# A change to a kernel

A Trainium2 kernel in Tile. Each change is traced through the code before it is run; then its result is given, and at the end why.

## The inputs

From the reference program:

~~~python
D_MODEL = 1024
BATCH = 1
SEQ = 256
DEPTH = 2
N_A = DEPTH // 2
N_B = DEPTH - N_A
CONV_WIDTH = 31
N_HEADS = 8
HEAD_DIM = 64
V_DIM = 2 * HEAD_DIM
QK_WIDTH = 2 * N_HEADS * HEAD_DIM
V_WIDTH = N_HEADS * V_DIM
N_BUCKETS = 32
MAX_DISTANCE = 128
Q_BLOCK = 128
N_EXPERTS = 16
N_GROUPS = 4
EXPERTS_PER_GROUP = N_EXPERTS // N_GROUPS
TOP_K = 2
D_EXPERT = 512
ALPHA = (2.0 * DEPTH) ** 0.25
BETA = (8.0 * DEPTH) ** -0.25
LN_EPS = 1e-5
DEPTH_2 = 1
N_META = 16
SSD_HEAD_DIM = 64
SSD_INNER = D_MODEL
SSD_HEADS = SSD_INNER // SSD_HEAD_DIM
SSD_GROUPS = 2
SSD_STATE = 128
SSD_CONV = 4
CHUNK = 128
SB_HEAD_DIM = 64
SB_WIDTH = D_MODEL
SB_HEADS = SB_WIDTH // SB_HEAD_DIM
MIX_WIDTH = SSD_INNER + SB_WIDTH
D_FF = 256 * ((8 * D_MODEL // 3 + 255) // 256)
FFN_CONV = 3
EPS = 1e-6
XBC_WIDTH = SSD_INNER + 2 * SSD_GROUPS * SSD_STATE
OFF_Z = 0
OFF_XBC = OFF_Z + SSD_INNER
OFF_DT = OFF_XBC + XBC_WIDTH
OFF_Q = OFF_DT + SSD_HEADS
OFF_K = OFF_Q + SB_WIDTH
OFF_V = OFF_K + SB_WIDTH
def setup_inputs(seed=0):
    out = dict(first_inputs(seed))
    for name, value in second_inputs(seed + 1).items():
        if name != "x":
            out[name + "_2"] = value
    return out
def setup_inputs(seed=0):
    import zlib
    import numpy as np
    out = dict(_drawn_inputs(seed))
    spreads = {}
    factors = {'b_subln_g': 2.852, 'ssd_conv_b_2': 6.832, 'ffn_conv_b_2': 8.0}
    for name, (base, spread) in spreads.items():
        noise = np.random.default_rng([zlib.crc32(name.encode()), seed]).standard_normal(out[name].shape)
        drawn = base * np.exp(spread * noise) if base else spread * noise
        out[name] = __import__('jax').numpy.asarray(drawn.astype(out[name].dtype))
    for name, factor in factors.items():
        out[name] = (out[name] * factor).astype(out[name].dtype)
    return out
~~~

## The kernel

This version passes the check below. Parts that the changes do not touch are left out, as marked.

~~~python
import math
from contextlib import ExitStack
import ml_dtypes
import numpy as np
import concourse.bass as bass
import concourse.tile as tile
from concourse import mybir
F32 = mybir.dt.float32
FR = mybir.dt.float32r
BF16 = mybir.dt.bfloat16
I32 = mybir.dt.int32
AF = mybir.ActivationFunctionType
ALU = mybir.AluOpType
AX = mybir.AxisListType
P = 128
D = 1024
KT = D // P
T = 256
TB = T // P
DEPTH = 2
CW = 31
# ... lines 22 to 24 left out
NE = 16
NG = 4
EG = 4
DE = 512
CAP = 64
ALPHA = (2.0 * DEPTH) ** 0.25
# ... lines 31 to 33 left out
L = NMETA + T
SH = 16
EPS = 1e-6
DFF = 2816
FT = DFF // P
XT = 12
# ... lines 40 to 46 stand in the diff
POOL_LO = (4, 11)
DIAGS = 5
LO_DVE = 4
LO_BOTH = 4
XH_ACT = (1, 2, 3)
LAGS = (6, 2, 2)
M0 = NMETA - 2
NM = L - M0
# ... lines 55 to 61 stand in the diff
COL_AT = {}
for _g, _c in COLS.items():
    _n = 0
    for _name, _w in _c:
        COL_AT[_name] = (_g, _n)
        _n += _w
ROWS = [("b_pw2", D), ("mix_g0", D), ("mix_b0", D), ("ffn_g0", D), ("ffn_b0", D), ("mix_g1", D), ("mix_b1", D),
        ("ffn_post", D), ("router_b", NE), ("dt_bias", 16), ("a_log", 16), ("lam", 256)]
# ... lines 70 to 75 left out
def shape_constants():
    i = np.arange(P)
    tie = np.where(np.arange(4)[None, :] < np.arange(4)[:, None], 0.0, np.finfo(np.float32).tiny)
    last = np.ones((P, 3))
    last[:112, 2] = 0.0
    return {
        "m": {"ident": np.eye(P), "iota": np.broadcast_to(1 + np.arange(CAP), (P, CAP)), "tie": np.broadcast_to(tie.reshape(1, 16), (P, 16))},
        "mb": {"before": i[:, None] < i[None, :], "ones_b": np.ones((P, P))},
        "e": {"tri": i[:, None] <= i[None, :], "mean": np.full((P, P), 1.0 / D), "ntri": -(i[:, None] >= i[None, :]).astype(np.float32),
              "ones": np.ones((P, P)), "nones": -np.ones((P, P)), "last": last},
        "eb": {"ident_b": np.eye(P), "mgt": np.where(i[:, None] > i[None, :], NEG, 0.0), "mge": np.where(i[:, None] >= i[None, :], NEG, 0.0),
               "mge_last": np.where((i[:, None] >= i[None, 112:]) | (i[:, None] < 112), NEG, 0.0)},
    }
def bucket_onehot():
    m = np.arange(384)
    rel = 255 - m
    n = np.maximum(rel, 0)
    nf = np.maximum(n, 1).astype(np.float32)
    me = N_BUCKETS // 2
    large = me + (np.log(nf / np.float32(me)) / np.float32(math.log(MAX_DISTANCE / me)) * np.float32(N_BUCKETS - me)).astype(np.int32)
    large = np.minimum(large, N_BUCKETS - 1)
    b = np.where(n < me, n, large)
    oh = (b[None, :] == np.arange(N_BUCKETS)[:, None]) & (rel >= 0)[None, :]
    neg = np.where(rel >= 0, 0.0, NEG)[None, :]
    out = np.zeros((N_BUCKETS + 1, 384), np.float32)
# ... lines 101 to 104 left out
for _g, _c in shape_constants().items():
# ... lines 106 to 109 left out
    CST[_g] = np.concatenate([np.asarray(_v, np.float32) for _v in _c.values()], 1).astype(ml_dtypes.bfloat16 if _g.endswith("b") else np.float32)
def feat(v):
    v = np.asarray(v)
    return v.reshape(-1, P).T
def pack(I):
    g = {k: np.asarray(v) for k, v in I.items()}
# ... lines 116 to 118 left out
    a["xT"] = x.T.reshape(KT, P, T).transpose(1, 0, 2)
    c = {}
    c["b_pw1"] = feat(g["a_b_pw1"][0])
    c["w_dw"] = g["a_w_dw"][0].T.reshape(KT, P, CW).transpose(1, 0, 2).reshape(P, -1)
    c["b_dw"] = feat(g["a_b_dw"][0])
# ... lines 124 to 136 left out
    c["fb"] = feat(g["ffn_conv_b_2"][0])
    c["ssd_d"] = feat(np.repeat(g["ssd_d_2"][0], 64))
    for l in range(DEPTH):
        c[f"mix_g{l}"] = feat(g["ln_mix_g"][l])
        c[f"mix_b{l}"] = feat(g["ln_mix_b"][l])
# ... lines 142 to 147 stand in the diff
        a[f"cols_{k}"] = np.concatenate([c[n] for n, _ in v], 1)
    r = {"b_pw2": g["a_b_pw2"][0], "mix_g0": g["ln_mix_g"][0], "mix_b0": g["ln_mix_b"][0],
         "ffn_g0": g["ln_ffn_g"][0], "ffn_b0": g["ln_ffn_b"][0], "mix_g1": g["ln_mix_g"][1],
         "mix_b1": g["ln_mix_b"][1], "ffn_post": g["ffn_post_g_2"][0], "router_b": g["router_bias"],
         "dt_bias": g["ssd_dt_bias_2"][0], "a_log": g["ssd_a_log_2"][0], "lam": g["b_lambda"][0].reshape(-1)}
    a["rows"] = np.concatenate([r[n] for n, _ in ROWS])[None]
# ... lines 154 to 156 left out
    rb = np.ones((N_BUCKETS + 1, NH), np.float32)
# ... lines 158 to 160 left out
    def units_p(w, order):
        k = w.shape[0] // P
        v = w.reshape(k, P, w.shape[1] // P, P).transpose(2, 1, 0, 3)
        v = v[np.asarray(order)]
# ... lines 165 to 172 left out
    for l in range(DEPTH):
        us = []
        for p in range(NE // 2):
            for nm in ("moe_w_gate", "moe_w_up", "moe_w_down"):
                ua = [units_q(g[nm][l][2 * p + s]) for s in range(2)]
                for h in range(2):
                    us.append(ua[0][h])
                    us.append(ua[1][h])
        a[f"moe{l}"] = np.stack(us)
    order = [0, 4, 1, 5, 2, 6, 3, 7]
    a["wk"] = units_p(g["w_kv"][:, :D], order)
    a["wq"] = units_p(g["b_w_q"][0], order)
    a["wv"] = np.concatenate([units_q(g["w_kv"][:, D + 512 * h:D + 512 * (h + 1)]) for h in range(2)])
    a["wo"] = units_q(g["b_w_o"][0])
    w_in_t = np.concatenate([w_in[:, 1024:2560], w_in[:, 2576:], w_in[:, :1024]], 1)
# ... lines 188 to 192 left out
    a["wout"] = np.concatenate([units_p(wo2[D:], range(KT)), units_p(wo2[:D], range(KT))])
    a["wup"] = units_p(g["w_up_2"][0], [t for j in range(FT) for t in (j, FT + j)])
    a["wdown"] = units_q(g["w_down_2"][0])
    return {k: np.ascontiguousarray(v) for k, v in a.items()}
class Net:
    LAG = LAGS[0]
    def __init__(self, tc, I, out, dbg=None):
        self.tc = tc
        self.nc = tc.nc
        self.I = I
# ... lines 203 to 206 left out
        self.live = []
# ... lines 208 to 212 left out
        self.held = {}
# ... lines 214 to 219 left out
        self.held[name] = pool.tile(list(src.shape), BF16 if name[-1] == "b" else F32, name=name)
        dma(self.held[name], src)
    def col(self, name, j=0, n=1):
        g, at = COL_AT[name]
        return self.held[f"cols_{g}"][:, at + j:at + j + n]
    def cst(self, name):
        g, at, n = CST_AT[name]
        return self.held[f"cst_{g}"][:, at:at + n]
    def row(self, name, pool, tag, late=False):
        at, n = ROW_AT[name]
# ... lines 230 to 235 left out
    def bank(self, name):
        return self.ps.tile([P, 512], F32, tag="ps", name=name)
    def pool(self, ctx, name, bufs, side="right", **k):
        return ctx.enter_context(self.tc.tile_pool(name=name, bufs=bufs, side=side, reuse_waits="tile", **k))
    def order(self, phases):
        plan = []
        add = lambda nm, *ix: plan.extend((nm, i, s) for i in ix for s in range(2))
# ... lines 243 to 251 left out
        if "D" in phases:
# ... lines 253 to 261 left out
    def issue(self, ring):
# ... lines 263 to 265 left out
        t = self.rings[ring].tile([P, 1024], F32, tag="unit", name=f"u_{nm}_{i}_{s}")
        self.nc.sync.dma_start(t, self.I[nm][i][:, s * 1024:(s + 1) * 1024])
        self.issued += 1
        self.live.append((nm, i, s, t, ring))
# ... lines 270 to 282 left out
    def half(self, nm, i, s):
# ... lines 284 to 287 left out
        self.used.append(ring)
# ... lines 289 to 295 left out
    def preload(self, table):
        a = self.nc.scalar
        i = a.preload_act_table_set(table) if isinstance(table, str) else a.preload_act_table(table)
        self.tc.keep_in_program_order(i)
    def warm(self, n):
        pw = self.bank("warm")
        for _ in range(n):
            m = self.nc.tensor.matmul(pw, self.warm_b, self.warm_b[:, 0:1].to_broadcast([P, 512]), start=True, stop=True)
            self.tc.keep_in_program_order(m)
    def split_half(self, w, s, lo=None, pin=None):
# ... lines 306 to 313 left out
        eng = lo or (nc.gpsimd if self.n_half % 2 else nc.vector)
# ... lines 315 to 322 left out
        mm(ps, lh, rh, start=first, stop=False)
        mm(ps, lh, rl, start=False, stop=False)
        mm(ps, ll, rh, start=False, stop=last)
# ... lines 326 to 337 left out
    def rsqrt_wide(self, pm, y, n, name):
# ... lines 339 to 341 left out
        if name == "mix":
            nc.scalar.activation(y, pm, AF.Ln, bias=self.eps)
# ... lines 344 to 346 left out
        nc.scalar.activation(y, y, AF.Exp, scale=-0.5)
# ... lines 348 to 350 left out
    def rsqrt_act(self, v, shape, name):
# ... lines 352 to 355 left out
        self.rooted = nc.scalar.activation(y, y, AF.Exp, scale=-0.5)
# ... lines 357 to 360 left out
    def normalize(self, src, dst, name, table=None):
        nc = self.nc
        mv = self.tiny.tile([P, TB, 2], F32, tag="bnmv", name=f"mv_{name}")
        for tb in range(TB):
            st = self.tiny.tile([P, 2, 6], F32, tag="bnst", name=f"st_{name}{tb}")
            for i in range(2):
                nc.vector.bn_stats(st[:, i], src[tb][i])
            nc.vector.bn_aggr(mv[:, tb], st)
# ... lines 369 to 375 left out
        for tb in range(TB):
            c = slice(tb, tb + 1)
            nc.vector.tensor_scalar(dst[tb][:, :512], src[tb][0], mv[:, tb, 0:1], r[:, c], op0=ALU.subtract, op1=ALU.mult)
            self.scaled = nc.scalar.activation(dst[tb][:, 512:], src[tb][1], AF.Identity, bias=nmr[:, c], scale=r[:, c])
    def norm_rows(self, xs, name, table=None):
        self.normalize([[x[:, :512], x[:, 512:]] for x in xs], xs, name, table)
    def to_fm(self, src, evac, name):
        nc = self.nc
        for i in range(KT // 2):
            bank = self.bank(f"fm_{name}{i}").rearrange("p (j t) -> p j t", j=2)
            for tb in range(TB):
                for j in range(2):
                    nc.tensor.transpose(bank[:, j, tb * P:(tb + 1) * P], src[tb][:, (2 * i + j) * P:(2 * i + j + 1) * P], self.ident)
            for j in range(2):
                evac(2 * i + j, bank[:, j])
    def affine(self, eng, out, x, g, b):
        self.tc.keep_in_program_order(eng.tensor_tensor(out, x, g, ALU.mult))
        eng.tensor_tensor(out, out, b, ALU.add)
    def build(self, phases="ABCDE"):
        tc, nc = self.tc, self.nc
        self.order(phases)
        with ExitStack() as ctx:
# ... lines 398 to 404 left out
            self.preload(AF.Sigmoid)
# ... lines 406 to 435 left out
            if "D" in phases:
# ... lines 437 to 451 left out
    def inject(self, name):
        xs = [self.act.tile([P, D], F32, tag=f"xacc{tb}", name=f"inj_{name}{tb}") for tb in range(TB)]
        for tb in range(TB):
# ... lines 455 to 459 left out
    def first_loads(self, between=lambda: None):
        nc = self.nc
        if self.plan and self.plan[0][0] == "pw1":
            for q in range(4):
                nc.sync.dma_start(self.xT[:, 2 * q:2 * q + 2], self.I["xT"][:, 2 * q:2 * q + 2])
# ... lines 465 to 469 left out
        self.ident = self.cst("ident")
        self.rbias = self.row("router_b", self.const, "router_b")
    def rel_bias(self, pool):
# ... lines 473 to 480 left out
        nc.scalar.activation(vec, pv[:NH, :384], AF.Copy)
        self.vecd = self.dram.tile([NH, P, 384], F32, name="vecd")
        nc.scalar.dma_start(self.vecd, vec.unsqueeze(1).to_broadcast([NH, P, 384]))
    def open_a(self, late, early):
# ... lines 485 to 490 left out
        self.xT = self.pe1.tile([P, KT, T], F32, tag="big0", name="xT")
    def phase_a(self, late, early, c3):
        nc = self.nc
        a, a2, e1, e2, e4 = self.pl, self.pl2, self.pe1, self.pe2, self.pe4
        xT = self.xT
        PADW = CW - 1
        xh = a.tile([P, KT, T], FR, tag="ah", name="xh")
        xl = a.tile([P, KT, T], FR, tag="al", name="xl")
        hp = e1.tile([P, KT, PADW + T], F32, name="hp")
        nc.gpsimd.memset(hp[:, :, :PADW], 0.0)
        first = self.unit("pw1", 0)
        ws = None
        for q in range(4):
            s = slice(2 * q, 2 * q + 2)
            if q in XH_ACT:
                nc.scalar.activation(xh[:, s], xT[:, s], AF.Copy)
            else:
                nc.vector.tensor_copy(xh[:, s], xT[:, s])
            nc.vector.tensor_tensor(xl[:, s], xT[:, s], xh[:, s].bitcast(F32), ALU.subtract)
# ... lines 510 to 512 left out
        wc = lambda j, k: self.col("w_dw", j * CW + k)
        NPE = len(CONV_PE)
        hph = e1.tile([P, NPE, PADW + T], FR, name="hph")
        hpl = e1.tile([P, NPE, PADW + T], FR, name="hpl")
        wch = e1.tile([P, NPE * CW], FR, name="wch")
        wcl = e1.tile([P, NPE * CW], F32, name="wcl")
        taps = self.col("w_dw", CONV_PE[0] * CW, NPE * CW)
        nc.gpsimd.tensor_copy(wch, taps)
        nc.gpsimd.tensor_tensor(wcl, taps, wch.bitcast(F32), ALU.subtract)
        def diags():
            n = 0
            for i in range(NPE):
                for k in range(0, CW, TAPS):
                    t = e4.tile([P, 2, TAPS, P], FR, tag="dg", name=f"dg{i}_{k}")
                    at, m = i * CW + k, min(TAPS, CW - k)
                    for s, w in enumerate((wch.bitcast(F32), wcl)):
                        if n < DIAGS or n % 2:
                            for q in range(m):
                                d = nc.scalar.activation(t[:, s, q], self.ident, AF.Copy, scale=w[:, at + q:at + q + 1])
                                if n == 0 and s == 0 and q == 0:
                                    self.tc.keep_in_program_order(d)
                        else:
                            nc.gpsimd.tensor_tensor(t[:, s, :m], self.ident.unsqueeze(1).to_broadcast([P, m, P]),
                                                    w[:, at:at + m].unsqueeze(2).to_broadcast([P, m, P]), ALU.mult)
                    n += 1
                    yield t
        def split_h(j):
            i = CONV_PE.index(j)
            nc.scalar.activation(hph[:, i], hp[:, j], AF.Copy)
            nc.gpsimd.tensor_tensor(hpl[:, i], hp[:, j], hph[:, i].bitcast(F32), ALU.subtract)
        def conv(js):
            for j in js:
                nc.vector.tensor_scalar(y[:, j], hp[:, j, 0:T], wc(j, 0), self.col("b_dw", j), op0=ALU.mult, op1=ALU.add)
                for k in range(1, CW):
                    nc.vector.scalar_tensor_tensor(y[:, j], hp[:, j, k:k + T], wc(j, k), y[:, j], op0=ALU.mult, op1=ALU.add)
        dgs, dg = diags(), []
        res = [self.act.tile([P, D], F32, tag=f"xacc{tb}", name=f"res{tb}") for tb in range(TB)]
        n = [self.act.tile([P, D], F32, tag=f"x{tb}", name=f"n{tb}") for tb in range(TB)]
        for j in range(KT):
            w = first if j == 0 else self.unit("pw1", j)
            if j - 1 in CONV_PE:
                split_h(j - 1)
            pb = self.bank(f"pw1_{j}").rearrange("p (s t) -> p s t", s=2)
# ... lines 556 to 564 left out
            nc.scalar.activation(sg, pb[:, 0], AF.Sigmoid, bias=self.col("b_pw1", KT + j))
            nc.vector.scalar_tensor_tensor(hp[:, j, PADW:], pb[:, 1], self.col("b_pw1", j), sg, op0=ALU.add, op1=ALU.mult)
            if 2 <= j < 2 + DIAGS:
                dg.append(next(dgs))
        split_h(KT - 1)
        bp2 = self.row("b_pw2", self.yy, "yl", late=True)
        for tb in range(TB):
            self.load(res[tb], self.I["x"][tb * P:(tb + 1) * P])
        for i, j in enumerate(CONV_PE):
            pc = self.bank(f"cv{j}")[:, :T]
            for c in range(0, CW, TAPS):
                t = dg.pop(0) if dg else next(dgs)
                for k in range(c, min(c + TAPS, CW)):
                    s = slice(k, k + T)
                    self.mm3(pc, t[:, 0, k - c], t[:, 1, k - c], hph[:, i, s], hpl[:, i, s], k == 0, k == CW - 1)
            nc.scalar.activation(y[:, j], pc, AF.Identity, bias=self.col("b_dw", j))
# ... lines 581 to 583 left out
        conv([j for j in range(KT) if j not in CONV_PE])
        self.dump("convy", y)
        halves = []
        for tb in range(TB):
            halves.append([self.bank(f"ty{tb}{h}") for h in range(2)])
            for j in range(KT):
                nc.tensor.transpose(halves[tb][j // 4][:, j % 4 * P:(j % 4 + 1) * P], y[:, j, tb * P:(tb + 1) * P], self.ident)
# ... lines 591 to 595 left out
        sh = a.tile([P, KT, T], FR, tag="ah", name="sh")
        sl = a.tile([P, KT, T], FR, tag="al", name="sl")
        def evac(j, pt):
            s = a2.tile([P, T], F32, tag="sil", name=f"sil{j}")
            nc.scalar.activation(s, pt, AF.Silu, bias=self.col("a_b", j), scale=self.col("a_g", j))
            nc.vector.tensor_copy(sh[:, j], s)
            nc.vector.tensor_tensor(sl[:, j], s, sh[:, j].bitcast(F32), ALU.subtract)
        self.to_fm(n, evac, "s")
        for tb in range(TB):
            self.tc.keep_in_program_order(nc.vector.scalar_tensor_tensor(res[tb], res[tb], ALPHA, bp2, op0=ALU.mult, op1=ALU.add))
# ... lines 606 to 610 left out
        self.norm_rows(res, "l0", AF.Sigmoid)
        late.close()
        self.open_ring(c3, "ring4", RING4)
        return res
    def proj_q(self, nm, units, ah, al, done, pp=None, lo=None):
        pp = pp or [[self.bank(f"{nm}_{tb}{nh}") for nh in range(2)] for tb in range(TB)]
        k0 = 0
        for u in units:
# ... lines 619 to 623 left out
            for kk, tb, nh in steps:
# ... lines 625 to 629 left out
                s = slice(nh * 512, nh * 512 + 512)
                t = slice(tb * P, tb * P + P)
# ... lines 632 to 637 left out
    def moe(self, l, n, gname, bname, last_rings, rows):
        nc = self.nc
        with ExitStack() as ctx:
            b1 = self.pool(ctx, f"mb1_{l}", 1)
            b2 = self.pool(ctx, f"mb2_{l}", 2)
# ... lines 643 to 649 stand in the diff
            def evac(j, pt):
                d = x1T[j // 2][:, j % 2]
                if j // 2 % 2 == 0:
                    nc.vector.tensor_scalar(d, pt, self.col(gname, j), self.col(bname, j), op0=ALU.mult, op1=ALU.add)
                else:
# ... lines 655 to 676 stand in the diff
                for tb in range(TB):
                    i = nc.vector.tensor_tensor(st[:, tb], self.cst("iota").unsqueeze(1).to_broadcast([P, 2, CAP]),
                                                posm[:, tb, 2 * p:2 * p + 2].unsqueeze(2).to_broadcast([P, 2, CAP]), ALU.is_equal)
                    if p == 1:
                        self.after(i, self.upped)
                return st
            def gather(p, st):
                xe = b1.tile([P, KT, P], F32, tag="xe", name=f"xe{l}{p}")
                for h in range(2):
                    px = self.bank(f"px{l}{p}{h}").rearrange("p (k s) -> p k s", k=4)
# ... lines 687 to 707 stand in the diff
            def col2(ps, a, b, ra, rb, first, last):
                nc.tensor.matmul(ps[0:64], a, ra, start=first, stop=last)
                self.upped = nc.tensor.matmul(ps[64:128], b, rb, start=first, stop=last)
            def two_halves(i, s, k):
                return [self.half(f"moe{l}", i + e, s).rearrange("p (k n) -> p k n", k=k) for e in range(2)]
            def up(p, q, xe, name):
                ps = self.bank(f"{name}{l}{p}")
                for h in range(2):
                    for s in range(2):
                        wa, wb = two_halves(12 * p + 4 * q + 2 * h, s, 2)
                        for kk in range(2):
                            k = 4 * h + 2 * s + kk
                            col2(ps, xe[:, k, 0:64], xe[:, k, 64:128], wa[:, kk], wb[:, kk], k == 0, k == KT - 1)
                return ps
            def combine(yh, yl, sT, p, last=None, tbs=range(TB)):
                pin = (lambda ins: self.after(ins, self.upped)) if last and p < 7 else lambda ins: None
                for tb in tbs:
                    for nh in range(2):
                        pc = last[tb][nh] if last else self.bank(f"pc{l}{p}{tb}{nh}")
                        s = slice(nh * 512, nh * 512 + 512)
                        pin(nc.tensor.matmul(pc, sT[:, tb], yh[:, s], start=not last, stop=False))
# ... lines 729 to 742 stand in the diff
                eng.tensor_tensor(xl, xacc[tb], xh.bitcast(F32), ALU.subtract)
                return xh, xl
            def residual(tb, xh, xl):
                for nh in range(2):
                    s = slice(nh * 512, (nh + 1) * 512)
                    nc.tensor.matmul(sums[tb][nh], identr, xh[:, s], start=True, stop=False)
                    nc.tensor.matmul(sums[tb][nh], identr, xl[:, s], start=False, stop=False)
            for p in range(8):
                if p == 7:
                    parts = split(0, "x0", "x1", nc.gpsimd)
                pg = up(p, 0, xe, "pg")
                if p == 7:
                    sums = [[self.bank(f"sum{l}{tb}{nh}") for nh in range(2)] for tb in range(TB)]
# ... lines 756 to 761 stand in the diff
                nc.scalar.activation(h, pg, AF.Silu)
                if p == 7:
                    self.preload("natural_log_exp_and_others")
                nc.vector.tensor_tensor(h, h, pu, ALU.mult)
                sT, gc = slots(p, st)
                if p < 7:
                    st = select(p + 1)
                    xe = gather(p + 1, st)
                if sums:
                    combine(*prev, sums, [0])
                pt = self.bank(f"pht{l}{p}").rearrange("p (k s) -> p k s", k=4)
                for k in range(4):
                    nc.tensor.transpose(pt[:, k], h[:, k * P:(k + 1) * P], self.ident)
                hT = b1.tile([P, 4, P], F32, tag="h", name=f"hT{l}{p}")
                nc.scalar.activation(hT[:, 0:2], pt[:, 0:2], AF.Copy)
                nc.vector.tensor_copy(hT[:, 2:4], pt[:, 2:4])
# ... lines 778 to 780 left out
                for hh in range(2):
                    for kk in range(2):
                        wa, wb = two_halves(12 * p + 8 + 2 * hh, kk, 1)
                        k = 2 * hh + kk
                        for nh in range(2):
                            s = slice(nh * 512, nh * 512 + 512)
                            col2(py[nh], hT[:, k, 0:64], hT[:, k, 64:128], wa[:, 0, s], wb[:, 0, s], k == 0, k == 3)
                yh = self.yy.tile([P, D], FR, tag="yh", name=f"yh{l}{p}")
                yl = self.yy.tile([P, D], FR, tag="yl", name=f"yl{l}{p}")
                for nh in range(2):
                    s = slice(nh * 512, nh * 512 + 512)
                    nc.scalar.activation(yh[:, s], py[nh], AF.Copy, scale=gc)
                    nc.vector.scalar_tensor_tensor(yl[:, s], py[nh], gc, yh[:, s].bitcast(F32), op0=ALU.mult, op1=ALU.subtract)
                prev = (yh, yl, sT, p)
            combine(*prev, sums)
            if f"y{2 * l + 1}0" in self.dbg:
                for tb in range(TB):
                    t = self.act.tile([P, D], F32, tag=f"xacc{tb}", name=f"d_{l}{tb}")
# ... lines 799 to 802 left out
        return [self.act.tile([P, D], F32, tag=f"xacc{tb}", name=f"y_{l}{tb}") for tb in range(TB)], sums
    def rank(self, pool, v, n, name):
# ... lines 805 to 810 left out
        nc.vector.tensor_tensor(d, vi, vj, ALU.subtract)
# ... lines 812 to 815 left out
    def route(self, l, b1, aff):
        nc = self.nc
        t1 = lambda name, shape, dt=F32, tag=None: b1.tile(shape, dt, tag=tag or name, name=f"{name}{l}")
        sel = t1("sel", [P, TB * NG, EG])
        nc.vector.tensor_tensor(sel.rearrange("p (t g) e -> p t (g e)", t=TB), aff, self.rbias.unsqueeze(1).to_broadcast([P, TB, NE]), ALU.add)
        rk = self.rank(b1, sel, EG, f"e{l}")
        top = t1("top", [P, TB * NG, EG])
        nc.vector.scalar_tensor_tensor(sel, rk, 1.5, sel, op0=ALU.is_lt, op1=ALU.mult)
        gs = t1("gs", [P, TB, NG])
        nc.vector.tensor_reduce(gs.rearrange("p t g -> p (t g)"), sel, AX.X, ALU.add)
        nc.vector.tensor_scalar(top, rk, 1.5, None, op0=ALU.is_lt)
        rg = self.rank(b1, gs, NG, f"g{l}")
        mask = t1("mask", [P, TB, NE], tag="sel")
        maskb = t1("maskb", [P, TB, NE], BF16)
# ... lines 830 to 833 left out
        nc.tensor.matmul(pp[:, 0:16], self.cst("before"), maskb[:, 0], start=True, stop=True)
        nc.tensor.matmul(pp[:, 16:32], self.cst("ones_b"), maskb[:, 0], start=True, stop=False)
        nc.tensor.matmul(pp[:, 16:32], self.cst("before"), maskb[:, 1], start=False, stop=True)
# ... lines 837 to 840 left out
        nmax = t1("nmax", [P, 1], I32)
        nc.vector.tensor_copy(nmax, nmf)
        posm = t1("posm", [P, TB, NE])
        nc.vector.scalar_tensor_tensor(posm, pp[:, 0:32].rearrange("p (t e) -> p t e", t=TB), 1.0, mask, op0=ALU.add, op1=ALU.mult)
        self.warm(W["pos"][l])
        gates = t1("gates", [P, TB, NE])
        nc.vector.tensor_tensor(gates, aff, mask, ALU.mult)
        def weights(over):
            gsum = t1("gsum", [P, TB])
            w = t1("gov", [P, TB, NE], tag="top") if over else gates
            nc.vector.tensor_reduce(gsum, gates, AX.X, ALU.add)
            nc.vector.reciprocal(gsum, gsum)
            nc.vector.tensor_tensor(w, gates, gsum.unsqueeze(2).to_broadcast([P, TB, NE]), ALU.mult)
            if over:
# ... lines 855 to 861 stand in the diff
            w = self.yy.tile([P, D], F32, tag="yl", name="ovw")[:, :512]
            nc.sync.dma_start(w, units[bass.ds(p * 12 + i, 1), :, kk * 512:(kk + 1) * 512].rearrange("o p n -> p (o n)"))
            return w
        count = nc.values_load(nmax[0:1, 0:1], min_val=0, max_val=T)
        with tc.If(count > CAP):
            gov = weights(True)
            for tb in range(TB):
                xT = b1.tile([P, KT, P], F32, tag="xe", name="ovx")
# ... lines 870 to 877 stand in the diff
                        for q in range(2):
                            ps = self.bank(f"ov{q}")
                            for k in range(KT):
                                nc.tensor.matmul(ps, xT[:, k], chunk(p, 4 * q + 2 * (k // 4) + s, k % 4), start=k == 0, stop=k == KT - 1)
                            pq.append(ps)
                        hh = self.yy.tile([P, 2, DE], F32, tag="yh", name="ovh")
                        h, hT = hh[:, 0], hh[:, 1].rearrange("p (k s) -> p k s", k=4)
                        nc.scalar.activation(h, pq[0], AF.Silu)
                        nc.vector.tensor_tensor(h, h, pq[1], ALU.mult)
                        pt = self.bank("ovt").rearrange("p (k s) -> p k s", k=4)
                        for k in range(4):
                            nc.tensor.transpose(pt[:, k], h[:, k * P:(k + 1) * P], self.ident)
                        nc.vector.tensor_copy(hT, pt)
                        for nh in range(2):
                            ps = self.bank("ovy")
                            for k in range(4):
                                nc.tensor.matmul(ps, hT[:, k], chunk(p, 8 + 2 * (k // 2) + s, 2 * (k % 2) + nh), start=k == 0, stop=k == 3)
                            x = xacc[tb][:, nh * 512:(nh + 1) * 512]
                            nc.vector.scalar_tensor_tensor(x, ps, gov[:, tb, s:s + 1], x, op0=ALU.mult, op1=ALU.add)
                    sh = b1.tile([P, NE - 2], F32, tag="h", name="ovsh")
                    nc.vector.tensor_copy(sh, gov[:, tb, 2:])
                    nc.vector.tensor_copy(gov[:, tb, :NE - 2], sh)
    def attention(self, n, c3):
# ... lines 901 to 909 left out
        g_row = self.row("ffn_g0", self.yy, "yh")
        b_row = self.row("ffn_b0", self.yy, "yl")
        top = ExitStack()
        ex = self.pool(top, "pcx", 1)
        xh = ex.tile([P, KT, T], FR, name="cxh")
        xl = ex.tile([P, KT, T], FR, name="cxl")
        def evac(j, pt):
            t = e4.tile([P, 384], F32, tag="e", name=f"xt{j}")[:, :T]
            self.moved = nc.scalar.activation(t, pt, AF.Identity, bias=self.col("ffn_b0", j), scale=self.col("ffn_g0", j))
            nc.vector.tensor_copy(xh[:, j], t)
            (nc.gpsimd if j in (1, 3, 5) else nc.vector).tensor_tensor(xl[:, j], t, xh[:, j].bitcast(F32), ALU.subtract)
# ... lines 921 to 929 left out
        xacc = n
        def dense(nm, u, done):
# ... lines 932 to 942 left out
            if nm == "wk":
                done(slice(0, 2), pb)
        V = [e1.tile([P, D], F32, name=f"V{tb}") for tb in range(TB)]
        def values(nh):
            pp = [self.bank(f"wv{nh}{tb}") for tb in range(TB)]
            for u in range(2):
                w = self.unit("wv", 2 * nh + u)
                for s in range(2):
                    wh, wl = [t.rearrange("p (k m) -> p k m", k=2) for t in self.split_half(w, s)]
                    for kk in range(2):
                        k = 4 * u + 2 * s + kk
                        for tb in range(TB):
                            t = slice(tb * P, tb * P + P)
                            self.mm3(pp[tb], xh[:, k, t], xl[:, k, t], wh[:, kk], wl[:, kk], k == 0, k == KT - 1)
            for tb in range(TB):
                nc.scalar.activation(V[tb][:, nh * 512:(nh + 1) * 512], pp[tb], AF.Copy)
        def project(u):
            kq = []
            for nm in ("wk", "wq"):
                t = e2.tile([P, 2, T], F32, tag=nm, name=f"{nm}T{u}")
                dense(nm, u, lambda s, pb: nc.scalar.activation(t[:, s], pb, AF.Copy))
                kq.append(t)
            return kq
        def bias(u):
# ... lines 967 to 969 left out
        def scores(u, kt, qt):
            bt = bias(u)
            pbs = {}
            for b in range(2):
                for hh in range(2):
                    pbs[hh, b] = self.bank(f"sc{u}{hh}{b}")
                for q in range(2):
                    for hh in range(2):
                        r = slice(64 * hh, 64 * hh + 64)
# ... lines 979 to 986 left out
            for b in range(2):
                for hh in range(2):
# ... lines 989 to 995 left out
                    nc.scalar.activation(e[:, :256], e[:, :256], AF.Exp, bias=m[:, 0:1], accum_out=sms[hh][:, b, 0:1])
                    nc.scalar.activation(e[:, 256:], e[:, 256:], AF.Exp, bias=m[:, 1:2], accum_out=sms[hh][:, b, 1:2])
                    es[hh, b] = e
            for hh in range(2):
# ... lines 1000 to 1002 left out
                for i, s in enumerate((slice(0, 256), slice(256, 384))):
                    nc.vector.tensor_scalar(es[hh, 1][:, s], es[hh, 1][:, s], sm[:, 1, i:i + 1], None, op0=ALU.mult)
                    nc.vector.scalar_tensor_tensor(es[hh, 0][:, s], es[hh, 0][:, s], sm[:, 0, i:i + 1], es[hh, 1][:, s], op0=ALU.mult, op1=ALU.add)
                out.append(es[hh, 0])
            return out
        oh = ol = None
        def flipped(u, ps):
            pTs = []
            for hh in range(2):
                pt = self.bank(f"pT{u}{hh}")
                for i in range(3):
                    nc.tensor.transpose(pt[:, i * P:(i + 1) * P], ps[hh][:, i * P:(i + 1) * P], self.ident)
                pT = e2.tile([P, 384], F32, tag="pT", name=f"pTs{u}{hh}")
                nc.scalar.activation(pT, pt[:, :384], AF.Copy)
                pTs.append(pT)
            return pTs
        def attend(u, pTs):
            po = self.bank(f"av{u}").rearrange("p (q h d) -> p q h d", q=2, h=2)
            for hh in range(2):
                pT = pTs[hh]
                vs = slice((2 * u + hh) * P, (2 * u + hh + 1) * P)
# ... lines 1024 to 1036 left out
        def finish(u, o):
            pt = self.bank(f"oT{u}").rearrange("p (h t) -> p h t", h=2)
# ... lines 1039 to 1053 left out
        for tb in range(TB):
# ... lines 1055 to 1057 left out
        ol = a.tile([P, NH, T], FR, tag="col", name="col")
# ... lines 1059 to 1075 left out
        add = lambda tb, nh, pp: nc.vector.tensor_tensor(
            xacc[tb][:, nh * 512:(nh + 1) * 512], pp, xacc[tb][:, nh * 512:(nh + 1) * 512], ALU.add)
# ... lines 1078 to 1116 left out
    def mixer(self, ctx, n, hT, xih, xil, e1):
# ... lines 1118 to 1157 left out
        def dense(done, at=0, n=L, nm="win", rhs=None):
# ... lines 1159 to 1173 left out
        def conv(t, dst):
            def done(pb):
# ... lines 1176 to 1178 left out
                wc = lambda k: self.col("cw", t * 4 + k)
# ... lines 1180 to 1196 left out
        st = {}
# ... lines 1198 to 1246 left out
        def ssd_decay():
            pa = self.bank("pacs")
# ... lines 1249 to 1283 left out
        def xtrans(j):
            px = self.bank(f"pxs{j}")
# ... lines 1286 to 1307 left out
        tiles = [(8, BC[:, 0]), (9, BC[:, 1]), (10, BC[:, 2]), (11, BC[:, 3])] + [(t, xs[:, t]) for t in range(KT)]
# ... lines 1309 to 1424 left out
        def zraw(j):
            def done(pb):
                st["z", j] = s2.tile([P, 3 + L], F32, tag="raw", name=f"zf{j}")[:, :NM]
# ... lines 1428 to 1502 left out
    def ffn(self, hT, mixT, e1):
        nc = self.nc
        with ExitStack() as ctx:
# ... lines 1506 to 1510 left out
            g_row = self.row("ffn_post", f1, "g_row")
# ... lines 1512 to 1522 left out
            def squares():
                for j in range(KT):
# ... lines 1525 to 1528 left out
                    eng, a = (nc.vector, nc.gpsimd)[j % 2], sums[j % 2]
                    eng.tensor_copy(a, sq) if j < 2 else eng.tensor_tensor(a, a, sq, ALU.add)
            hm = [self.act.tile([P, D], F32, tag=f"x{tb}", name=f"hm{tb}") for tb in range(TB)]
            def back(tb, h):
                pt = self.bank(f"hm{tb}{h}")
# ... lines 1534 to 1550 left out
            def gate_up(j, ps):
# ... lines 1552 to 1556 left out
                wc = lambda k: self.col("fw", 3 * j + k)
# ... lines 1558 to 1623 left out
    I = {}
    for name, v in arrays.items():
        I[name] = nc.dram_tensor(f"in_{name}", v.shape, mybir.dt.from_np(v.dtype), kind="ExternalInput").ap()
# ... lines 1627 to 1631 left out
~~~

## The check

Each version is built for the chip and then run in the instruction-level simulator with its race detector on. The run must end, and the outputs must be finite and agree with the reference within bounds. A version can fail by a data race, a semaphore race, a deadlock, NaN or inf, wrong values, a read of memory that it has not written, or a refusal by the build. The simulator fills memory that was never written with NaN and refuses most reads of bytes that still belong to an earlier tile. Tile gives a tile its slot at its first write; tiles of one tag take their slots in the order in which the code first writes them, while other ready work may be reordered; a deadlock over slots is found when the kernel is built.

## Change 1, to the kernel above

~~~diff
--- before.py
+++ after.py
@@ -40,7 +40,7 @@
 NEG = -1e30
 RING2 = 16
 RING3 = (4, 8)
-RING4 = 8
+RING4 = 5
 W = dict(start=16, a=16, l0=16, lg=9, pos=(4, 6), f0=22, f1=22, l1=18, mix=20)
 CONV_PE = (5, 6, 7)
 TAPS = 4
@@ -55,7 +55,7 @@
 COLS = {
     "a": [("b_pw1", 16), ("w_dw", KT * CW), ("b_dw", KT), ("a_g", KT), ("a_b", KT)],
     "m": [("subln_g", 1), ("mix_g0", KT), ("mix_b0", KT), ("ffn_g0", KT), ("ffn_b0", KT), ("mix_g1", KT), ("mix_b1", KT),
-          ("router_w", KT * NE)],
+          ("router_w", KT * NE), ("groups", NE)],
     "e": [("fin_g", KT), ("fin_b", KT), ("mix_pre", KT), ("cw", XT * 4), ("cb", XT), ("ssd_g", KT), ("sb_g", KT), ("mix_post", KT),
           ("ffn_pre", KT), ("fw", FT * 3), ("fb", FT), ("ssd_d", KT), ("w_dt", KT * 16)],
 }
@@ -142,6 +142,7 @@
     c["ffn_g0"] = feat(g["ln_ffn_g"][0])
     c["ffn_b0"] = feat(g["ln_ffn_b"][0])
     c["router_w"] = g["router_w"].reshape(KT, P, NE).transpose(1, 0, 2).reshape(P, -1)
+    c["groups"] = (np.arange(P)[:, None] % 32 == np.arange(NE)[None, :]).astype(np.float32)
     w_in = g["w_in_2"][0]
     c["w_dt"] = w_in[:, 2560:2576].reshape(KT, P, 16).transpose(1, 0, 2).reshape(P, -1)
     for k, v in COLS.items():
@@ -643,7 +644,11 @@
             self.LAG = LAGS[1]
             self.retire = {r: f"moe{l}" for r in last_rings}
             xacc = n
-            x1 = [self.act.tile([P, D], F32, tag=f"x{tb}", name=f"x1_{l}{tb}") for tb in range(TB)]
+            xnh, xnl = [], []
+            for tb in range(TB):
+                xnh.append(self.act.tile([P, D], FR, tag=f"x{tb}", name=f"nh_{l}{tb}"))
+                xnl.append(b1.tile([P, D], FR, tag=f"nl{tb}", name=f"nl_{l}{tb}"))
+                nc.scalar.activation(xnh[tb], n[tb], AF.Copy)
             g_row, b_row = rows
             half = b1.tile([P, KT // 2, T], F32, tag="xe", name=f"x1T{l}")
             x1T = [half[:, 0:2], half[:, 2:4]] + [b1.tile([P, 2, T], F32, tag=t, name=f"x1T{l}{t}") for t in ("S", "sT")]
@@ -655,22 +660,21 @@
                     nc.scalar.activation(d, pt, AF.Identity, bias=self.col(bname, j), scale=self.col(gname, j))
             self.to_fm(n, evac, f"x1T{l}")
             lg = self.bank(f"lg{l}")
-            affT = b1.tile([NE, T], F32, tag="h", name=f"affT{l}")
-            rw = self.col("router_w", 0, KT * NE).rearrange("p (k e) -> p k e", k=KT)
             for k in range(KT):
-                nc.tensor.matmul(lg[:NE, :T], rw[:, k], x1T[k // 2][:, k % 2], start=k == 0, stop=k == KT - 1)
-            nc.scalar.activation(affT, lg[:NE, :T], AF.Sigmoid)
+                r = slice(32 * (k % 4), 32 * (k % 4) + 32)
+                nc.tensor.matmul(lg[r, :T], self.col("router_w", NE * k, 32), x1T[k // 2][:, k % 2], start=k < 4, stop=k >= 4)
+            lgs = b1.tile([P, T], F32, tag="h", name=f"lgs{l}")
+            nc.scalar.activation(lgs, lg[:, :T], AF.Copy)
             pa = self.bank(f"aff{l}")
             for tb in range(TB):
-                nc.tensor.transpose(pa[:, tb * NE:(tb + 1) * NE], affT[:, tb * P:(tb + 1) * P], self.ident[:NE, :NE])
-            aff = pa[:, :TB * NE].rearrange("p (t e) -> p t e", t=TB)
+                nc.tensor.matmul(pa[:, tb * NE:(tb + 1) * NE], lgs[:, tb * P:(tb + 1) * P], self.col("groups", 0, NE), start=True, stop=True)
+            aff = b1.tile([P, TB, NE], F32, name=f"affs{l}")
+            nc.scalar.activation(aff, pa[:, :TB * NE].rearrange("p (t e) -> p t e", t=TB), AF.Sigmoid)
             self.warm(W["lg"])
-            for tb, eng in enumerate((nc.vector, nc.gpsimd)):
-                self.affine(eng, x1[tb], n[tb], g_row, b_row)
             for tb in range(TB):
-                self.tc.keep_in_program_order(nc.scalar.activation(xacc[tb], x1[tb], AF.Copy, scale=ALPHA))
+                self.tc.keep_in_program_order(nc.vector.tensor_tensor(xnl[tb], n[tb], xnh[tb].bitcast(F32), ALU.subtract))
             posm, nmax, weights = self.route(l, b1, aff)
-            sts = b1.tile([P, 2, TB, 2, CAP], F32, tag="S", name=f"S{l}")
+            sts = b1.tile([P, 2, TB, 2, CAP], FR, tag="S", name=f"S{l}")
             sTs = b1.tile([P, 2, TB, P], FR, tag="sT", name=f"sT{l}")
             def select(p):
                 st = sts[:, p % 2]
@@ -687,21 +691,25 @@
                     for k in range(4):
                         c = slice((4 * h + k) * P, (4 * h + k + 1) * P)
                         for tb in range(TB):
-                            nc.tensor.matmul(px[:, k], x1[tb][:, c], st[:, tb].rearrange("p e s -> p (e s)"), start=tb == 0, stop=tb == TB - 1)
-                    if h:
-                        nc.scalar.activation(xe[:, 4 * h:4 * h + 4], px, AF.Copy)
-                    else:
-                        nc.vector.tensor_copy(xe[:, 4 * h:4 * h + 4], px)
+                            sel = st[:, tb].rearrange("p e s -> p (e s)")
+                            nc.tensor.matmul(px[:, k], xnh[tb][:, c], sel, start=tb == 0, stop=False)
+                            nc.tensor.matmul(px[:, k], xnl[tb][:, c], sel, start=False, stop=tb == TB - 1)
+                    for k in range(4):
+                        j = 4 * h + k
+                        if k % 2:
+                            nc.scalar.activation(xe[:, j], px[:, k], AF.Identity, bias=self.col(bname, j), scale=self.col(gname, j))
+                        else:
+                            nc.vector.tensor_scalar(xe[:, j], px[:, k], self.col(gname, j), self.col(bname, j), op0=ALU.mult, op1=ALU.add)
                 return xe
             def slots(p, st):
                 pt = self.bank(f"pst{l}{p}")
                 sT = sTs[:, p % 2]
                 gc = b2.tile([P, 1], F32, tag="gc", name=f"gc{l}{p}")
                 for tb in range(TB):
-                    nc.tensor.transpose(pt[:, tb * P:(tb + 1) * P], st[:, tb].rearrange("p e s -> p (e s)"), self.ident)
+                    nc.tensor.transpose(pt[:, tb * P:(tb + 1) * P], st[:, tb].rearrange("p e s -> p (e s)").bitcast(F32), self.ident)
                 for e in range(2):
                     for tb in range(TB):
-                        nc.tensor.matmul(pt[64 * e:64 * e + 64, TB * P:TB * P + 1], st[:, tb, e], gates[:, tb, 2 * p + e:2 * p + e + 1], start=tb == 0, stop=tb == TB - 1)
+                        nc.tensor.matmul(pt[64 * e:64 * e + 64, TB * P:TB * P + 1], st[:, tb, e].bitcast(F32), gates[:, tb, 2 * p + e:2 * p + e + 1], start=tb == 0, stop=tb == TB - 1)
                 nc.vector.tensor_copy(sT, pt[:, :TB * P].rearrange("p (t s) -> p t s", t=TB))
                 nc.vector.tensor_copy(gc, pt[:, TB * P:TB * P + 1])
                 return sT, gc
@@ -729,14 +737,15 @@
                         pin(nc.tensor.matmul(pc, sT[:, tb], yl[:, s], start=False, stop=not last or p == 7))
                         if not last:
                             nc.vector.tensor_tensor(xacc[tb][:, s], pc, xacc[tb][:, s], ALU.add)
+            identr = b1.tile([P, P], FR, name=f"identr{l}")
+            nc.vector.tensor_copy(identr, self.ident)
             st = select(0)
-            self.overflow(l, b1, x1, weights, nmax, xacc)
             self.preload(AF.Silu)
             xe = gather(0, st)
-            gates = weights(False)
+            for tb in range(TB):
+                nc.vector.scalar_tensor_tensor(xacc[tb], n[tb], ALPHA, g_row, op0=ALU.mult, op1=ALU.mult)
+                nc.vector.scalar_tensor_tensor(xacc[tb], b_row, ALPHA, xacc[tb], op0=ALU.mult, op1=ALU.add)
             prev = sums = None
-            identr = b1.tile([P, P], FR, name=f"identr{l}")
-            nc.vector.tensor_copy(identr, self.ident)
             def split(tb, high, low, eng):
                 xh, xl = [self.act.tile([P, D], FR, tag=t, name=f"x{c}_{l}{tb}") for c, t in (("h", high), ("l", low))]
                 nc.scalar.activation(xh, xacc[tb], AF.Copy)
@@ -756,6 +765,9 @@
                     residual(0, *parts)
                     parts = split(1, "xacc0", "x0", nc.vector)
                 pu = up(p, 1, xe, "pu")
+                if p == 0:
+                    self.overflow(l, b1, xnh, xnl, identr, gname, bname, weights, nmax, xacc)
+                    gates = weights(False)
                 if p == 7:
                     residual(1, *parts)
                 h = b1.tile([P, DE], F32, tag="h", name=f"h{l}{p}")
@@ -855,7 +867,7 @@
                 nc.vector.scalar_tensor_tensor(w, posm, CAP + 0.5, w, op0=ALU.is_gt, op1=ALU.mult)
             return w
         return posm, nmax, weights
-    def overflow(self, l, b1, x1, weights, nmax, xacc):
+    def overflow(self, l, b1, xnh, xnl, identr, gname, bname, weights, nmax, xacc):
         nc, tc = self.nc, self.tc
         units = self.I[f"moe{l}"]
         def chunk(p, i, kk):
@@ -870,8 +882,11 @@
                 for h in range(2):
                     pt = self.bank("ovt").rearrange("p (k s) -> p k s", k=4)
                     for k in range(4):
-                        nc.tensor.transpose(pt[:, k], x1[tb][:, (4 * h + k) * P:(4 * h + k + 1) * P], self.ident)
-                    nc.vector.tensor_copy(xT[:, 4 * h:4 * h + 4], pt)
+                        j = 4 * h + k
+                        c = slice(j * P, (j + 1) * P)
+                        nc.tensor.matmul(pt[:, k], xnh[tb][:, c], identr, start=True, stop=False)
+                        nc.tensor.matmul(pt[:, k], xnl[tb][:, c], identr, start=False, stop=True)
+                        nc.vector.tensor_scalar(xT[:, j], pt[:, k], self.col(gname, j), self.col(bname, j), op0=ALU.mult, op1=ALU.add)
                 with tc.For_i(0, NE // 2) as p:
                     for s in range(2):
                         pq = []
~~~

### Trace

**1. Hunks.**
- `RING4` goes from 8 to 5: slots of `[P, 1024]` F32, 4096 bytes each.
- `COLS["m"]` gains `("groups", NE)`, and `pack` fills it.
- `x1` is replaced by `xnh` (act, tags `x0`/`x1`, FR) and `xnl` (b1, tags `nl0`/`nl1`, FR).
- The router runs in four 32-row strips of bank `lg`. `lgs` (tag `h`) and a matmul against `groups` replace the transposes, and `aff` moves to SBUF.
- The affine and the ALPHA copy go; `xnl` is written; `sts` becomes FR.
- `gather` does two matmuls per block, with the affine in the evacuation.
- `slots` takes F32 views.
- `identr` moves up, `xacc` is formed after `gather(0)`, and overflow plus `weights(False)` move into p == 0.
- Overflow builds `xT` from `xnh`, `xnl` and `identr`.

**2. Space.** The ring gives back 3 * 4096 = 12288 bytes. `xnl` adds 2 * 4096 = 8192, `aff` 2 * 16 * 4 = 128, `groups` 64. While ring4 is open the balance is 3904 bytes lower. Whether ring4 is open in the second `moe` depends on left-out lines, so the total cannot be formed there. `lgs` is 1 KiB in a tag already sized 2 KiB by `h`.

**3. Five slots: can the ring stall?** `two_halves` takes a pair, `half(i, s)` and `half(i+1, s)`, so two units are consumed together. Five slots exceed the pair plus `LAGS[1]` = 2. The bodies of `issue` and `half` are mostly left out; the printed lines show no need for more than five.

**4. Does the 32-column weight slice leave its data?** `self.col("router_w", NE * k, 32)`: k=0 takes columns 0..31, k=3 takes 48..79, k=7 takes 112..143. `router_w` has 128 columns, so k=7 reads 16 beyond it. `("groups", NE)` follows immediately and `pack` concatenates in `COLS` order, so 128..143 are the written `groups` values. Every read lies in one filled tile.

**5. Strip accumulation.** k=0 writes rows 0..31 with start, k=1 rows 32..63, k=3 rows 96..127; k=4 returns to rows 0..31 with start False, and k=7 to rows 96..127. Could k=1's start spoil k=0's open group? The Trainium skill's PSUM page makes the zero region bank times written quadrants and calls groups in different quadrants independent. Each strip is exactly one quadrant. Strip starts 0, 32, 64 and 96 are legal column tiles. All 128 rows of `lg[:, :T]` are written before `lgs` copies them.

**6. Are the surplus rows harmful?** Rows 16..31 of a strip hold x_k against the next block's weights, finite but meaningless. `groups` is 1 where p % 32 == e with e < 16, so those rows meet zeros. For e, rows e, 32+e, 64+e and 96+e sum blocks (0,4), (1,5), (2,6), (3,7): all eight. `lgs` as stationary `[128, 128]` against `[128, 16]` gives token rows, as the transposes did. tb=1's start clears bits but not tb=0's finished data. Sigmoid after the sum is the same function.

**7. In-place `n`.** `xacc = n`. The readers of the normalized values are the `to_fm` transposes, the `xnh` copy, the `xnl` subtraction and the first `scalar_tensor_tensor`. All precede or are the overwrite in program order, and Tile tracks that write-after-read. `gather` reads only `xnh` and `xnl`. The formula is n * ALPHA * g, then b * ALPHA added: ALPHA * (n*g + b), equal to the old copy of `x1`. `g_row` and `b_row` are read before any later `yh`/`yl` tile's first write in the code.

**8. Gather.** For p=0, h=0, k=0: tb=0 high starts, tb=0 low, tb=1 high, tb=1 low stops. k=1 starts in other columns after k=0 has stopped. h=1, k=3 gives j=7, feature columns 896..1023, matching `col(gname, 7)` in feature-major layout. Both operands are FR: `xnh` from an FR activation output, `xnl` from an FR subtraction, `st` from `is_equal` into FR, with 0 and 1 exact. High plus low keeps the precision of the residual.

ScalarE and VectorE alternate reads of one `px` bank. The PSUM page makes simultaneous reads a collision; Tile's bank tracking serializes same-bank pairs of two engines within a tensor, so no overlap arises.

**9. Empty slots.** Formerly an empty slot gathered zero; now it becomes the bias b. Does that reach the output? Its expert result is finite and is multiplied by `gc`, which is `st` transposed times `gates`, and that is 0 for an empty column. Its `sT` row is zero as well. Nothing leaks.

**10. `gates` order.** `weights(True)` sees unnormalised gates, and `weights(False)` normalises in place (`w = ... else gates`). The new order is overflow, then `weights(False)`, both before `slots(0, st)`, the first closure use of `gates`. No earlier caller of `slots` exists.

**11. Overflow in the middle of p == 0.** `ovx` uses b1 tag `xe`, with one slot. Its prior tile is `xe` of `gather(0)`, last read in `up(p, 1, xe, "pu")`, which stands above the call. The next is `gather(1)`, below. `ovsh` uses tag `h` after `lgs`, whose readers finished in the router, and before `h = b1.tile(...)`. No cycle is formed by these tags.

`pg` and `pu` hold two PSUM banks across the If. The overflow body has `ovt`, `ov0`, `ov1`, then `ovt` and `ovy`. PSUM has eight banks; the pool's count is left out, but five simultaneously live is a generous bound. Ring DMAs before the If wait only on earlier PE reads for slots that held `moe` units.

**12. Overflow values.** `xnh.T @ identr` plus `xnl.T @ identr` is the transpose of n; the affine by `gname`/`bname` gives x1 transposed. `identr` is written before `select(0)`. `xacc` is formed before the p loop, so the overflow's adds land on complete values, and the first `combine` comes later. PE writing block k+1 while VectorE reads block k of `ovt` is ordered by the same bank tracking.

**13. Tag `x0` at the end.** `split(0, "x0", "x1")` at p == 7 overwrites `xnh`'s slots. The last `xnh` read is `gather(7)`, written in iteration p == 6. The slot release is ahead of the write.

**14. Activation tables.** `preload(AF.Silu)` no longer stands behind the If. If it moved ahead of the Sigmoid that forms `aff`, the ScalarE page says the compiler puts a load before an activation needing one, so this is a matter of cost. Identity and Copy are fillers in every set.

**15. Remaining views.** `st` is viewed as F32 both for the transpose with `self.ident` and against F32 `gates`, so dtypes agree; `sts` keeps its 2 KiB in tag `S`, after the last router read of `x1T`.

**16. Weighing.** No certain fault was found. The riskiest new access is the k=7 weight read past `router_w`, closed by `("groups", NE)` following it in `COLS`; next is the moved `ovx`, closed by its place after `up(p, 1, ...)`. Residual doubt lies in the left-out ring code and in second-layer space. The forecast is a pass.

Verdict before the run: it passes the check (chance of passing: 82 in 100).

### Result

The version deadlocked.

~~~text
DeadlockException: Deadlock detected!
Tile u_moe0_29_0_2465 (needed by I-2466, InstDMACopy from kernel.py::268) is waiting for a slot of tag 'unit' of pool 'ring5' (bufs=8); all of that tag's slots are held by u_moe0_10_0_1414, u_moe0_10_1_1418, u_moe0_11_0_1416, u_moe0_11_1_1420, u_moe0_12_0_1422, u_moe0_13_0_1424, u_moe0_8_1_1410, u_moe0_9_1_1412.
Tile u_moe0_37_0_2537 (needed by I-2538, InstDMACopy from kernel.py::268) is waiting for a slot of tag 'unit' of pool 'ring4' (bufs=5); all of that tag's slots are held by u_moe0_16_1_1687, u_moe0_17_1_1689, u_moe0_18_0_1691, u_moe0_18_1_1695, u_moe0_19_0_1693.
Tile ovt_1946 (needed by I-1938, BassTileConditionalBlock from kernel.py::878) is waiting for a slot of tag 'ps' of pool 'ps' (bufs=8); only 2 of that tag's slots are held (by pg00_1862, pu00_1891), but this control-flow block can't start until as many are free as its body uses.
Tile u_moe0_27_1_2457 (needed by I-2458, InstDMACopy from kernel.py::268) is waiting for a slot of tag 'unit' of pool 'ring3' (bufs=4); all of that tag's slots are held by u_moe0_26_1_2451, u_moe0_27_0_2449, u_moe0_8_0_1403, u_moe0_9_0_1405.
Tile u_moe0_33_0_2504 (needed by I-2505, InstDMACopy from kernel.py::268) is waiting for a slot of tag 'unit' of pool 'ring2' (bufs=16); all of that tag's slots are held by u_moe0_12_1_1583, u_moe0_13_1_1585, u_moe0_14_0_1672, u_moe0_14_1_1676, u_moe0_15_0_1674, u_moe0_15_1_1678, u_moe0_21_1_1883, u_moe0_22_0_1885, u_moe0_22_1_1894, u_moe0_23_0_1892, u_moe0_23_1_1900, u_moe0_24_0_1902, u_moe0_24_1_1910, u_moe0_25_0_1908, u_moe0_25_1_1916, u_moe0_26_0_1918.
Tile u_moe0_35_1_2529 (needed by I-2530, InstDMACopy from kernel.py::268) is waiting for a slot of tag 'unit' of pool 'ring1' (bufs=6); all of that tag's slots are held by u_moe0_16_0_1680, u_moe0_17_0_1682, u_moe0_19_1_1867, u_moe0_20_0_1869, u_moe0_20_1_1877, u_moe0_21_0_1875.
If the tiles on a line above must be live at the same time, raise bufs= for their tag or give some of them another tag.
[cut]
~~~

## Trying a fix

The `ovt_1946` line is the root: the block starting at line 878 waits for tag `ps` (8 slots), and only `pg00_1862` and `pu00_1891` hold any, yet six free banks are too few. Its printed body first writes more than eight `ps` tiles, so it likely reserves all eight. Change 1 put the call between `pu = up(p, 1, xe, "pu")` and the readers `activation(h, pg, AF.Silu)` and `tensor_tensor(h, h, pu, ALU.mult)`. Step 11 counted only five banks as live at once. The ring lines, each with its own slots, appear to follow. The list is cut. The call must follow both readers, yet precede `slots` and `gather(1)`. There `h` is live, and `ovsh` shares its tag in `b1`, a pool of one slot, so `ovsh` needs another slot. Tag `yl`, already used by `ovw`, supplies it. Placing the call before `gather(0)` would undo the late overflow.

~~~diff
--- before.py
+++ after.py
@@ -766,7 +766,4 @@
                     parts = split(1, "xacc0", "x0", nc.vector)
                 pu = up(p, 1, xe, "pu")
-                if p == 0:
-                    self.overflow(l, b1, xnh, xnl, identr, gname, bname, weights, nmax, xacc)
-                    gates = weights(False)
                 if p == 7:
                     residual(1, *parts)
@@ -776,4 +773,7 @@
                     self.preload("natural_log_exp_and_others")
                 nc.vector.tensor_tensor(h, h, pu, ALU.mult)
+                if p == 0:
+                    self.overflow(l, b1, xnh, xnl, identr, gname, bname, weights, nmax, xacc)
+                    gates = weights(False)
                 sT, gc = slots(p, st)
                 if p < 7:
@@ -910,5 +910,5 @@
                             x = xacc[tb][:, nh * 512:(nh + 1) * 512]
                             nc.vector.scalar_tensor_tensor(x, ps, gov[:, tb, s:s + 1], x, op0=ALU.mult, op1=ALU.add)
-                    sh = b1.tile([P, NE - 2], F32, tag="h", name="ovsh")
+                    sh = self.yy.tile([P, NE - 2], F32, tag="yl", name="ovsh")
                     nc.vector.tensor_copy(sh, gov[:, tb, 2:])
                     nc.vector.tensor_copy(gov[:, tb, :NE - 2], sh)
~~~

At the new place `pg` and `pu` have been read, so all eight banks can come free, and `xe` of `gather(0)` is finished too. `h` stays live over the block without a rival for its slot. `ovsh` is smaller than the `yl` tiles and adds no bytes. The rows in `yy` were read when `xacc` was formed. Doubt remains about the left-out ring code, the cut message and the second layer, but a pass is likelier. Chance of passing: 77 in 100.

The patched version passed the check.

The run confirms the new call place and the `ovsh` tag together; neither was tested alone, and the patched version was not run on a chip. The patch cures the fault and keeps the overflow late, giving up only `h`'s Silu and product after the block. "The call must follow both readers" is too strong: before `gather(0)`, with `xacc` formed first, it meets no live `pg`. The printed lines read `g_row` and `b_row` for either layer when `xacc` is formed; where those rows are held, and how many slots `yl` has in `yy`, rests on left-out lines.

## Why change 1 failed

The message gives the rule: a block "can't start until as many are free as its body uses"; how the builder counts that is not shown. The holders could not be freed first either: their release runs through the tile `h`, and `ovsh`, written earlier in the code, had the same tag in a one-slot pool. Before the change the call stood ahead of `gather(0, st)` and the `p` loop, where neither bank had yet been written.

On a chip. The build stops while the instructions are being ordered, so no program exists and nothing reaches a chip.

The trace in hindsight. Step 11 went wrong. It saw that "`pg` and `pu` hold two PSUM banks across the If", then closed with "five simultaneously live is a generous bound". That assumed the block takes slots one at a time as ordinary code does, and nothing checked this. Conditional blocks are scheduled as a discrete unit, and counting `bank` calls in the body gives 24 tiles of tag `ps` against six free slots.

The same step placed `ovsh` before `h = b1.tile(...)` and declared "No cycle is formed by these tags". That order is what kept `h`, and so the release of `pg` and `pu`, behind the block.

Its remark "Ring DMAs before the If wait only on earlier PE reads", taken for slots that held `moe` units, is not refuted: every ring DMA waiting in the printed lines, such as I-2458, is numbered after the block's I-1938. The remark left those later DMAs out: `u_moe0_27_1_2457` waits on a ring holding `u_moe0_8_0_1403`, read only after the block. Step 3's five-slot ring is not what the block waits for: the patched version keeps `RING4 = 5` and passes.

To carry over. When a Tile conditional block is moved, list the tiles of each tag still live across its new place, and compare the free slots with all the tiles of that tag its body allocates, taken up to the tag's `bufs`, not with a peak live count; the kernel before the change also makes 24 `bank` calls in this body and builds with eight slots. Check too whether the readers that would free them need a tag the body writes first.
